# A change to a kernel

A Trainium2 kernel in Tile. Each change is traced through the code before it is run; then its result is given, and at the end why.

## The inputs

From the reference program:

~~~python
D_MODEL = 2048
BATCH = 1
SEQ = 512
DEPTH = 1
D_MIX = D_MODEL
D_RWKV = D_MIX // 2
RWKV_HEAD = 64
RWKV_HEADS = D_RWKV // RWKV_HEAD
D_POOL = D_MIX - D_RWKV
POOL_WINDOWS = (2, 4, 8, 16)
N_POOL_GROUPS = len(POOL_WINDOWS)
POOL_GROUP = D_POOL // N_POOL_GROUPS
DECAY_LORA = max(32, int(round(1.8 * D_RWKV ** 0.5 / 32)) * 32)
AAA_LORA = max(32, int(round(1.8 * D_RWKV ** 0.5 / 32)) * 32)
GATE_LORA = max(32, int(round(0.6 * D_RWKV ** 0.8 / 32)) * 32)
RWKV_SPLITS = (D_RWKV, 2 * D_RWKV, 3 * D_RWKV, 3 * D_RWKV + DECAY_LORA, 3 * D_RWKV + DECAY_LORA + AAA_LORA)
N_RWKV_COLS = 3 * D_RWKV + DECAY_LORA + AAA_LORA + GATE_LORA
D_IN = N_RWKV_COLS + D_POOL
D_FF = ((8 * D_MODEL // 3 + 255) // 256) * 256
CONV_WIDTH = 3
N_MOD = 6
RMS_EPS = 1e-6
GN_EPS = 64e-5
L2_EPS = 1e-12
kernel_name = 'hymba_rwkv7_pool_convffn_adaln'
_drawn_inputs = setup_inputs
def setup_inputs(seed: int = 0) -> dict:
    key = jax.random.key(seed)
    ks = jax.random.split(key, 27)
    L = DEPTH
    def nrm(k, shape, scale):
        return jax.random.normal(k, shape, jnp.float32) * scale
    ratio = jnp.arange(D_RWKV, dtype=jnp.float32) / (D_RWKV - 1)
    w0 = (-7.0 + 5.0 * ratio ** 0.85 + 0.5)[None, :] + nrm(ks[5], (L, D_RWKV), 0.1)
    return {
        'x': nrm(ks[0], (BATCH, SEQ, D_MODEL), 1.0),
        'c': nrm(ks[1], (BATCH, D_MODEL), 1.0),
        'w_ada': nrm(ks[2], (L, D_MODEL, N_MOD * D_MODEL), D_MODEL ** -0.5),
        'b_ada': nrm(ks[3], (L, N_MOD * D_MODEL), 0.01),
        'norm1_g': 1.0 + nrm(ks[4], (L, D_MODEL), 0.05),
        'w_in': nrm(ks[6], (L, D_MODEL, D_IN), D_MODEL ** -0.5),
        'mu_shift': jax.random.uniform(ks[7], (L, N_RWKV_COLS), jnp.float32),
        'w0': w0,
        'w2': nrm(ks[8], (L, DECAY_LORA, D_RWKV), 0.5 * DECAY_LORA ** -0.5),
        'a0': nrm(ks[9], (L, D_RWKV), 0.1),
        'a2': nrm(ks[10], (L, AAA_LORA, D_RWKV), AAA_LORA ** -0.5),
        'g2': nrm(ks[11], (L, GATE_LORA, D_RWKV), GATE_LORA ** -0.5),
        'k_k': 0.85 + nrm(ks[12], (L, D_RWKV), 0.05),
        'k_a': 1.0 + nrm(ks[13], (L, D_RWKV), 0.05),
        'r_k': nrm(ks[14], (L, RWKV_HEADS, RWKV_HEAD), 0.1),
        'ln_x_w': 1.0 + nrm(ks[15], (L, D_RWKV), 0.05),
        'ln_x_b': nrm(ks[16], (L, D_RWKV), 0.01),
        'pool_w': nrm(ks[17], (L, N_POOL_GROUPS, POOL_GROUP, POOL_GROUP), POOL_GROUP ** -0.5),
        'pool_b': nrm(ks[18], (L, N_POOL_GROUPS, POOL_GROUP), 0.01),
        'pool_scale': 1.0 + nrm(ks[19], (L, D_POOL), 0.05),
        'w_out': nrm(ks[20], (L, D_MIX, D_MODEL), D_MIX ** -0.5),
        'norm2_g': 1.0 + nrm(ks[21], (L, D_MODEL), 0.05),
        'w_up': nrm(ks[22], (L, D_MODEL, 2 * D_FF), D_MODEL ** -0.5),
        'conv_w': nrm(ks[23], (L, CONV_WIDTH, 2 * D_FF), CONV_WIDTH ** -0.5),
        'conv_b': nrm(ks[24], (L, 2 * D_FF), 0.01),
        'w_down': nrm(ks[25], (L, D_FF, D_MODEL), D_FF ** -0.5),
        'norm_f_g': 1.0 + nrm(ks[26], (D_MODEL,), 0.05),
    }
def setup_inputs(seed=0):
    import zlib
    import numpy as np
    out = dict(_drawn_inputs(seed))
    spreads = {}
    factors = {'b_ada': 3.512,
     'w2': 2.745,
     'a0': 5.366,
     'ln_x_w': 4.883,
     'ln_x_b': 46.041,
     'pool_b': 8.0,
     'pool_scale': 2.686,
     'conv_b': 8.0}
    for name, (base, spread) in spreads.items():
        noise = np.random.default_rng([zlib.crc32(name.encode()), seed]).standard_normal(out[name].shape)
        drawn = base * np.exp(spread * noise) if base else spread * noise
        out[name] = jnp.asarray(drawn.astype(out[name].dtype))
    for name, factor in factors.items():
        out[name] = (out[name] * factor).astype(out[name].dtype)
    return out
~~~

## The kernel

This version passes the check below. Parts that the changes do not touch are left out, as marked.

~~~python
from contextlib import ExitStack
import numpy as np
import concourse.bass as bass
import concourse.tile as tile
from concourse import mybir
from concourse._compat import with_exitstack
F32 = mybir.dt.float32
F32R = mybir.dt.float32r
BF16 = mybir.dt.bfloat16
AF = mybir.ActivationFunctionType
ALU = mybir.AluOpType
PSUM = bass.MemoryType.PSUM
P = 128
T = 512
D = 2048
KT = D // P
NF = 44
NP = 8
NC = 4
C = 64
NK = T // C
NQ = 4
WC = 512
NW = 10
NWF = 8
Q = float(np.exp(-0.5))
# ... lines 27 to 30 left out
for _name, _w in (
    ("b_ada", 96), ("n1", 16), ("n2", 16), ("nf", 16), ("mu", 27), ("w0", 8), ("a0", 8),
    ("kk", 8), ("ka", 8), ("rk", 8), ("lnw", 8), ("lnb", 8), ("pb", 8), ("psc", 8),
    ("cw", 264), ("cb", 88),
):
# ... lines 36 to 46 stand in the diff
    V, S, G, PE = nc.vector, nc.scalar, nc.gpsimd, nc.tensor
    cp = ctx.enter_context(tc.tile_pool(name="const", bufs=1))
    actp = ctx.enter_context(tc.tile_pool(name="act", bufs=1))
    wp = ctx.enter_context(tc.tile_pool(name="wts", bufs=2))
    vec = cp.tile([P, NCOL], F32, tag="vec", name="vec")
    nc.sync.dma_start(vec, a["vec"][:, :])
    cmat = cp.tile([P, 4, P], F32, tag="cmat", name="cmat")
    nc.sync.dma_start(cmat, a["cmat"][:, :, :])
    ident, bones, cent, ones = (cmat[:, i, :] for i in range(4))
    masks = cp.tile([P, 2, C], F32, tag="masks", name="masks")
# ... lines 57 to 67 stand in the diff
        return vec[:, COLS[name] + i : COLS[name] + i + 1]
    def cols(name, lo, hi):
        return vec[:, COLS[name] + lo : COLS[name] + hi]
    eps = cp.tile([P, 3], F32, tag="eps", name="eps")
# ... lines 72 to 74 left out
    drv = cp.tile([P, 27 + 8 + 8], F32, tag="drv", name="drv")
    V.tensor_scalar(drv[:, 0:27], cols("mu", 0, 27), -1.0, 1.0, op0=ALU.mult, op1=ALU.add)
    V.tensor_scalar(drv[:, 27:35], cols("ka", 0, 8), -1.0, 1.0, op0=ALU.mult, op1=ALU.add)
    V.tensor_mul(drv[:, 35:43], cols("pb", 0, 8), cols("psc", 0, 8))
    mod = cp.tile([P, 96], F32, tag="mod", name="mod")
    gsc1 = cp.tile([P, KT], F32, tag="gsc1", name="gsc1")
    gsc2 = cp.tile([P, KT], F32, tag="gsc2", name="gsc2")
# ... lines 82 to 93 stand in the diff
        PE.matmul(ps, wh, xl, start=False, stop=False)
        return PE.matmul(ps, wl, xh, start=False, stop=stop)
# ... lines 96 to 103 stand in the diff
        return last
    def slots(k, tag="a"):
        return (actp.tile([P, T], F32R, tag=f"{tag}h{k}", name=f"{tag}h{k}"),
                actp.tile([P, T], F32R, tag=f"{tag}l{k}", name=f"{tag}l{k}"))
    def split_act(k, src):
        hi, lo = slots(k)
        S.copy(hi, src)
        V.tensor_tensor(lo, src, hi[:, :].bitcast(F32), op=ALU.subtract)
        return hi, lo
    def modulate(hi, lo, tmp, x, rstd, scale, bias):
        V.scalar_tensor_tensor(tmp, x, scale, rstd, op0=ALU.mult, op1=ALU.mult)
        S.activation(hi, tmp, AF.Identity, bias=bias)
        V.scalar_tensor_tensor(lo, tmp, bias, hi.bitcast(F32), op0=ALU.add, op1=ALU.subtract)
    def rms_stats(ps, acts, start=True, stop=True):
# ... lines 118 to 130 left out
    cact = tc.dram_tile([1, D], F32, name="cact")
    mixd = [tc.dram_tile([P, T], F32, name=f"mixd{i}") for i in range(16)]
    first = {}
    p0ctx = ExitStack()
    p0 = p0ctx.enter_context(tc.tile_pool(name="p0", bufs=1))
    if True:
# ... lines 137 to 141 left out
        for i in range(8):
            xt = p0.tile([P, 2, T], F32, tag=f"x{i}", name=f"x{i}")
# ... lines 144 to 146 left out
        with tc.tile_pool(name="ps00", bufs=1, space=PSUM) as ps00:
            pst = ps00.tile([P, NC], F32, tag="st", name="pst")
            acc = p0.tile([P, T], F32, tag="sacc", name="sacc")
# ... lines 150 to 164 left out
        for k in range(KT):
            for part in (1, 0):
                j = part * 16 + k
                wa = p0.tile([P, D], F32, tag="wa", name="wa", bufs=4)
                nc.sync.dma_start(wa, a["ada1"][j, :, :])
                jk = p0.tile([P, D], BF16, tag="jk", name="jk", bufs=1)
# ... lines 171 to 174 left out
            V.tensor_add(mod[:, k : k + 1], mod[:, k : k + 1], col("b_ada", k))
            h = p0.tile([P, T], F32, tag="h", name="h", bufs=2)
            hi, lo = slots(k)
            modulate(hi[:, :], lo[:, :], h, xs[k], rstd, gsc1[:, k : k + 1], mod[:, k : k + 1])
            H.append((hi, lo))
            for i0 in range(0, 8, WC // P):
                wh, wl = split_weights(a["win0"][k, :, i0 * P : i0 * P + WC])
                for ii in range(WC // P):
                    sl = slice(ii * P, (ii + 1) * P)
                    mm3(pf[i0 + ii], wh[:, sl], wl[:, sl], *H[k], start=k == 0, stop=k == KT - 1)
        p0ctx.close()
        actx = ExitStack()
        ra = actx.enter_context(tc.tile_pool(name="ra", bufs=1))
        if True:
            def shift(ps, m, dst):
# ... lines 190 to 203 stand in the diff
                shift(pf[1 + i], 25 + i, t)
                S.activation(t, t, AF.Sigmoid)
                hi = ra.tile([P, T], F32R, tag=f"xgh{i}", name=f"xgh{i}")
                S.copy(hi, t)
                xgh.append(hi)
            xg1h, xg2 = xgh
# ... lines 210 to 252 stand in the diff
        return psa.tile([P, T], F32, tag="mm", name="mm", bufs=2)
    def batch():
        return psa.tile([P, 2, T], F32, tag="bt", name="bt", bufs=2)
    def chain():
        return psa.tile([P, 2, T], F32, tag="ch", name="ch")
    def win_tile(fi):
        ps = mmtile()
        project(ps, a["win1"][fi - 8, :, :], H)
# ... lines 261 to 287 stand in the diff
    def rows(t):
        return t[:, 0 : 2 * T].rearrange("p (s t) -> p s t", t=C)
    def lead(t):
        return t[:, 0 : 2 * NK * (C + 1)].rearrange("p (s t) -> p s t", t=C + 1)
    def flat(t):
        return t[:, 0 : 2 * T]
    def wide(ps):
# ... lines 295 to 301 stand in the diff
            lw = ra.tile([P, 3, P], F32, tag="lw", name="lw", bufs=2)
            nc.sync.dma_start(lw, a["lora"][2 * g + x, :, :, :])
            lws.append(lw)
        def c2(name, x):
            return col(name, 2 * g + x)
        psw, psal = batch(), batch()
        for x in range(2):
# ... lines 309 to 377 stand in the diff
            for i in range(4):
                o = 64 * s + 16 * i
# ... lines 380 to 406 stand in the diff
            pv = prod[:, 0 : s * n].rearrange("p (j t) -> p j t", j=s)
            yv = xyl[:, 1, 0:s, s + 1 : 16]
            V.tensor_tensor(pv, xyl[:, 1, 0:s, s : s + 1].to_broadcast([P, s, n]),
# ... lines 410 to 432 stand in the diff
                ps = batch()
                for c in range(NK):
                    for x, h in HEADS:
                        PE.matmul(cells(ps)[tk(x, h), x, c, :], slab(Y)[ty(h), x, c, :], slab(pm)[ty(h), x, c, :],
                                  start=True, stop=True)
# ... lines 438 to 444 stand in the diff
        Y = slab(Y)
        ps = batch()
        for c in range(NK):
# ... lines 448 to 463 stand in the diff
            for x, h in HEADS:
                PE.matmul(pc[tk(x, h), x, C : 2 * C], Y[ty(h), x, c, :], R[ty(h), x, :], start=True, stop=True)
            S.copy(ua[:, :, c, :], pc[:, :, C : 2 * C])
            if c == NK - 1:
                break
            f = [fdec[:, NK * x + c, :] for x in range(2)]
            if c:
                sf = ra.tile([P, 2, C], F32, tag="sf", name="sf", bufs=2)
# ... lines 472 to 481 stand in the diff
                if c:
# ... lines 483 to 492 stand in the diff
        ps = batch()
        with tc.issue_after(last.ins):
            for c in range(NK):
                for x, h in HEADS:
                    o = cells(ps)[HS[h], x, c, :]
                    PE.matmul(o, tv[tk(x, h), x, c, :], sk[tk(x, h), x, c, 1, :], start=c == 0, stop=False)
                for x, h in HEADS:
# ... lines 500 to 506 stand in the diff
            PE.matmul(pv[:, x, :], bones, two(rs)[:, x, :], start=True, stop=True)
        S.activation(flat(rs), wide(pv), AF.Ln, bias=eps[:, 1:2], scale=1.0 / 64)
        S.activation(flat(rs), flat(rs), AF.Exp, scale=-0.5)
        V.tensor_mul(flat(rs), flat(y), flat(rs))
        for x in range(2):
            S.activation(two(rs)[:, x, :], two(rs)[:, x, :], AF.Identity, bias=c2("lnb", x), scale=c2("lnw", x))
        V.tensor_add(flat(rs), flat(rs), flat(bv))
        pg = batch()
        for x in range(2):
            lw = lws[x]
            gw = ra.tile([P, 3, P], F32R, tag="gw", name="gw")
            S.copy(gw[:, 0:2, :], lw[:, 1:3, :])
            V.tensor_tensor(gw[:, 2, :], lw[:, 1, :], gw[:, 0, :].bitcast(F32), op=ALU.subtract)
            V.tensor_tensor(gw[32:64, 1, :], lw[32:64, 2, :], gw[32:64, 1, :].bitcast(F32), op=ALU.subtract)
            PE.matmul(pg[:, x, :], gw[:, 0, :], xg1h, start=True, stop=False)
            PE.matmul(pg[:, x, :], gw[:, 0, :], xg1l, start=False, stop=False)
            PE.matmul(pg[:, x, :], gw[:, 2, :], xg1h, start=False, stop=False)
# ... lines 524 to 534 stand in the diff
            nc.sync.dma_start(d, t)
            sp[p, i] = d
# ... lines 537 to 591 stand in the diff
        return
    rb = ctx.enter_context(tc.tile_pool(name="rb", bufs=1, reuse_waits="tile"))
    psm = ctx.enter_context(tc.tile_pool(name="psm", bufs=8, space=PSUM, reuse_waits="tile"))
# ... lines 595 to 597 left out
    def half(acts, hf):
        sl = slice(hf * HT, (hf + 1) * HT)
        return [(h[:, sl], l[:, sl]) for h, l in acts]
    def sumsq(acc, src, lo, hi, fresh):
# ... lines 602 to 609 left out
    def residual(f, ps, gate, acc, lo, hi, fresh):
        V.scalar_tensor_tensor(x2[f][:, lo:hi], ps, gate, x2[f][:, lo:hi], op0=ALU.mult, op1=ALU.add)
        sumsq(acc, x2[f][:, lo:hi], lo, hi, fresh)
# ... lines 613 to 620 left out
    def second_norm(hf, rstd, k):
        hs = slice(hf * HT, (hf + 1) * HT)
        t = rb.tile([P, T], F32, tag="h2", name="h2", bufs=2)[:, 0:HT]
        hi, lo = H2[k]
        modulate(hi[:, hs], lo[:, hs], t, x2[k][:, hs], rstd, gsc2[:, k : k + 1], mod[:, 48 + k : 49 + k])
    def up_first(hf, k):
        hs = slice(hf * HT, (hf + 1) * HT)
        wh, wl = split_weights(a["wup0"][k, :, :], G if hf == 0 and k % 2 else V)
        for i in range(4):
            sl = slice(i * P, (i + 1) * P)
# ... lines 631 to 654 stand in the diff
        residual(f, ps, mod[:, 32 + f : 33 + f], acc, hf * HT, (hf + 1) * HT, False)
    for f in range(NW, KT):
        out_half(0, f)
    for f in range(NW, KT):
        if f == NW + 1:
            dg = norm_rows(acc[:, 0:HT])
        if f == NW + 2:
            rstd0 = norm_bcast(dg)
        if f >= NW + 2:
            for k in range(3 * (f - NW - 2), 3 * (f - NW - 1)):
# ... lines 665 to 685 left out
    for i in range(4):
        t = slot(8 + i)
        nc.sync.dma_start(t, cact[0:1, i * T : (i + 1) * T].partition_broadcast(P))
        cbs.append(t)
    modg = cp.tile([P, 4, KT], F32, tag="modg", name="modg")
# ... lines 691 to 697 stand in the diff
                                       accum_out=modg[:, kq, j : j + 1])
    def up_tile(n):
        ps = bank()
        project(ps, a["wup"][n, :, :], H2)
        return ps
    def conv(ps, j, tag):
        y = rb.tile([P, T], F32, tag=tag, name=tag, bufs=2)
        S.activation(y, ps, AF.Identity, bias=col("cb", j), scale=col("cw", 176 + j))
        V.scalar_tensor_tensor(y[:, 1:T], ps[:, 0 : T - 1], col("cw", 88 + j), y[:, 1:T], op0=ALU.mult, op1=ALU.add)
        V.scalar_tensor_tensor(y[:, 2:T], ps[:, 0 : T - 2], col("cw", j), y[:, 2:T], op0=ALU.mult, op1=ALU.add)
        return y
    j0 = 0
    for gi, gn in enumerate(GROUPS):
        A = []
        for jj in range(gn):
# ... lines 713 to 716 left out
            after = V.tensor_mul(yv, yv, yg)
# ... lines 718 to 725 left out
            V.tensor_add(mod[:, 80:96], modg[:, 0, :], cols("b_ada", 80, 96))
# ... lines 727 to 732 left out
        else:
            acc = rb.tile([P, T], F32, tag="acc", name="acc")
# ... lines 735 to 764 left out
def pack(x, c, w_ada, b_ada, norm1_g, w_in, mu_shift, w0, w2, a0, a2, g2, k_k, k_a, r_k, ln_x_w, ln_x_b,
# ... lines 766 to 768 left out
    C = np.ascontiguousarray
# ... lines 770 to 776 left out
    put("b_ada", b_ada[0]); put("n1", norm1_g[0]); put("n2", norm2_g[0]); put("nf", norm_f_g)
    mu = np.zeros(27 * P, f)
    mu[: 3360] = A(mu_shift[0])
    mu[3360:3424] = np.tile(mu[3328:3360], 2)
    put("mu", mu)
    put("w0", w0[0]); put("a0", a0[0]); put("kk", k_k[0]); put("ka", k_a[0]); put("rk", A(r_k[0]).reshape(-1))
    put("lnw", ln_x_w[0]); put("lnb", ln_x_b[0]); put("pb", A(pool_b[0]).reshape(-1)); put("psc", pool_scale[0])
    put("cw", A(conv_w[0]).reshape(-1)); put("cb", conv_b[0])
    o["vec"] = vec
    o["c"] = A(c)
# ... lines 787 to 793 stand in the diff
        for i, n in enumerate("rkv"):
            starts[f"{n}{p}"] = i * 1024 + p * P
        starts[f"u{p}"] = 3360 + p * P
    blk = np.zeros((35, KT, P, P), f)
    for i, n in enumerate(WIN_ORDER):
        w = 32 if n == "T2" else P
        for c in range(3 if n == "T2" else 1):
            blk[i, :, :, c * w : c * w + w] = wi[:, starts[n] : starts[n] + w].reshape(KT, P, w)
    o["win0"] = C(blk[:8].transpose(1, 2, 0, 3)).reshape(KT, P, 8 * P)
    o["win1"] = C(blk[8:].transpose(0, 2, 1, 3)).reshape(27, P, KT * P)
# ... lines 804 to 806 left out
    o["wout"] = ftiles(C(A(w_out[0]).reshape(KT, P, D)[MIX_ORDER]).reshape(D, D))
# ... lines 808 to 819 left out
    i = np.arange(P)
    eye = np.eye(P, dtype=f)
    bo = (i[:, None] // 64 == i[None] // 64).astype(f)
    o["cmat"] = C(np.stack([eye, bo, eye - bo / f(64), np.ones((P, P), f)], 1))
    ti = (i % 64)[:, None]
    ss = np.arange(64)[None]
    o["mask2"] = C(np.stack([(ti < ss).astype(f), (ti <= ss).astype(f)], 1))
    ml = np.zeros((P, 2, 64), f)
    for n, kb in enumerate((4, 5)):
# ... lines 829 to 835 stand in the diff
    import concourse.bacc as bacc
    from concourse.bass_utils import run_bass_kernel_spmd
    arrays = pack(**inputs)
    nc = bacc.Bacc("TRN2", target_bir_lowering=False, num_devices=1)
    args = {
        n: nc.dram_tensor(n, v.shape, mybir.dt.from_np(v.dtype), kind="ExternalInput").ap()
        for n, v in arrays.items()
    }
    out = nc.dram_tensor("out", (P, KT, T), F32, kind="ExternalOutput").ap()
# ... lines 845 to 849 left out
~~~

## The check

Each version is built for the chip and then run in the instruction-level simulator with its race detector on. The run must end, and the outputs must be finite and agree with the reference within bounds. A version can fail by a data race, a semaphore race, a deadlock, NaN or inf, wrong values, a read of memory that it has not written, or a refusal by the build. The simulator fills memory that was never written with NaN and refuses most reads of bytes that still belong to an earlier tile. Tile gives a tile its slot at its first write; tiles of one tag take their slots in the order in which the code first writes them, while other ready work may be reordered; a deadlock over slots is found when the kernel is built.

## Change 1, to the kernel above

~~~diff
--- before.py
+++ after.py
@@ -36,11 +36,15 @@
     COLS[_name] = _n
     _n += _w
 NCOL = _n
+POOLS = (3, 1, 2, 0)
 WIN_ORDER = ["T0", "T1", "T2", "r0", "k0", "v0", "r1", "k1", "v1"]
-for _p in range(2, NP):
+for _p in range(2, 6):
     WIN_ORDER += [f"r{_p}", f"k{_p}", f"v{_p}"]
-WIN_ORDER += [f"u{_j}" for _j in (6, 7, 2, 3, 4, 5, 0, 1)]
-MIX_ORDER = [14, 15, 10, 11, 12, 13, 0, 1, 2, 3, 4, 5, 6, 7, 8, 9]
+WIN_ORDER += [f"u{2 * _g + _i}" for _g in POOLS for _i in range(2)]
+for _p in range(6, NP):
+    WIN_ORDER += [f"r{_p}", f"k{_p}", f"v{_p}"]
+MIX_ORDER = [8 + 2 * _g + _i for _g in POOLS for _i in range(2)] + [0, 1, 2, 3, 4, 5, 6, 7]
+NM = 14
 @with_exitstack
 def block_kernel(ctx, tc, a, out, stop=None, dbg=None):
     nc = tc.nc
@@ -57,11 +61,9 @@
     nc.sync.dma_start(masks, a["mask2"][:, :, :])
     mlev = cp.tile([P, 2, 64], F32, tag="mlev", name="mlev")
     nc.sync.dma_start(mlev, a["mlev"][:, :, :])
-    scanm = cp.tile([P, 2 * NK, C + 1], F32, tag="scanm", name="scanm")
+    scanm = cp.tile([P, 2 * NK, C + 1], BF16, tag="scanm", name="scanm")
     nc.gpsimd.memset(scanm, 1.0)
     nc.gpsimd.memset(scanm[:, :, 0:1], 0.0)
-    lanei = cp.tile([P, 16, 16], F32, tag="lanei", name="lanei")
-    nc.sync.dma_start(lanei, a["lanei"][:, :, :])
     prec = cp.tile([P, 16], F32, tag="prec", name="prec")
     nc.sync.dma_start(prec, a["prec"][:, :])
     def col(name, i):
@@ -82,12 +84,13 @@
     b1p = cp.tile([P, KT], F32, tag="b1p", name="b1p")
     V.tensor_scalar_add(b1p, cols("b_ada", 16, 32), 1.0)
     def split_weights(src, eng=V):
+        w = src.shape[-1]
         raw = wp.tile([P, WC], F32, tag="wraw", name="wraw", bufs=4)
-        nc.sync.dma_start(raw, src)
+        nc.sync.dma_start(raw[:, 0:w], src)
         hi = wp.tile([P, WC], F32R, tag="whi", name="whi", bufs=3)
-        S.copy(hi, raw)
+        S.copy(hi[:, 0:w], raw[:, 0:w])
         lo = wp.tile([P, WC], F32R, tag="wlo", name="wlo", bufs=3)
-        eng.tensor_tensor(lo, raw, hi[:, :].bitcast(F32), op=ALU.subtract)
+        eng.tensor_tensor(lo[:, 0:w], raw[:, 0:w], hi[:, 0:w].bitcast(F32), op=ALU.subtract)
         return hi, lo
     def mm3(ps, wh, wl, xh, xl, start, stop):
         PE.matmul(ps, wh, xh, start=start, stop=False)
@@ -96,8 +99,9 @@
     def project(ps, src, acts, start=True, stop=True, engs=(V,)):
         n = len(acts)
         for k0 in range(0, n, WC // P):
-            wh, wl = split_weights(src[:, k0 * P : k0 * P + WC], engs[k0 // 4 % len(engs)])
-            for kk in range(WC // P):
+            nk = min(WC // P, n - k0)
+            wh, wl = split_weights(src[:, k0 * P : (k0 + nk) * P], engs[k0 // 4 % len(engs)])
+            for kk in range(nk):
                 k = k0 + kk
                 sl = slice(kk * P, (kk + 1) * P)
                 last = mm3(ps, wh[:, sl], wl[:, sl], *acts[k], start=start and k == 0, stop=stop and k == n - 1)
@@ -190,14 +194,15 @@
                 S.activation(dst, ps, AF.Copy, scale=drv[:, m : m + 1])
                 V.scalar_tensor_tensor(dst[:, 1:T], ps[:, 0 : T - 1], col("mu", m), dst[:, 1:T],
                                        op0=ALU.mult, op1=ALU.add)
-            def quad_tile(name):
-                return ra.tile([P, 2 * (16 + T)], F32, tag="q4", name=name, bufs=12)
+            WID = {"EM": 2 * (16 + T), "EP": 2 * (16 + T), "K": 2 * (16 + T)}
+            def cell(tag, name):
+                return ra.tile([P, WID.get(tag, 2 * T)], F32, tag=tag, name=name)
             def two(t):
                 return t[:, 0 : 2 * T].rearrange("p (x t) -> p x t", x=2)
             xwa = ra.tile([P, T], F32, tag="xwa", name="xwa")
             shift(pf[0], 24, xwa)
             S.activation(xwa[0:64, :], xwa[0:64, :], AF.Tanh)
-            xg = two(quad_tile("xg"))
+            xg = two(cell("X", "xg"))
             xgh = []
             for i in range(2):
                 t = xg[:, i, :]
@@ -210,43 +215,45 @@
             xg1l = ra.tile([P, T], F32R, tag="xg1l", name="xg1l")
             V.tensor_tensor(xg1l, xg[:, 0, :], xg1h[:, :].bitcast(F32), op=ALU.subtract)
             V.tensor_tensor(xg2[64:96, :], xg[64:96, 1, :], xg2[64:96, :].bitcast(F32), op=ALU.subtract)
-            rkv0 = [quad_tile(n) for n in "rkv"]
+            RKV = ("R", "K", "V")
+            rkv0 = [cell(RKV[i], "rkv"[i]) for i in range(3)]
             for i, (t, x, m) in enumerate(((0, 0, 0), (1, 0, 8), (2, 0, 16), (0, 1, 1), (1, 1, 9))):
                 shift(pf[3 + i], m, two(rkv0[t])[:, x, :])
             ps0ctx.close()
     def load_pw(gi):
-        t = ra.tile([P, T], F32, tag="war", name="pw", bufs=3)
-        pw = t.rearrange("p (i d) -> p i d", i=2)
+        t = ra.tile([P, 2 * T], F32, tag="war", name="pw", bufs=2)
+        pw = t[:, 0:T].rearrange("p (i d) -> p i d", i=2)
         nc.sync.dma_start(pw, a["poolw"][gi, :, :, :])
         return pw
-    def padded(name):
-        return quad_tile(name).rearrange("p (x t) -> p x t", x=2)
-    def pool_front(gi, upad):
+    def padded(t):
+        return t.rearrange("p (x t) -> p x t", x=2)
+    def pool(gi):
         win = WINS[gi]
+        pw = load_pw(gi)
+        upad = padded(cell("K", "upad"))
+        V.memset(upad[:, :, 0:16], 0.0)
+        for i in range(2):
+            nc.sync.dma_start(upad[:, i, 16:], su[gi, i])
         cur, lo, step = upad, 1, 1
         while step < win:
-            nxt = padded("sw")
+            nxt = padded(cell("EP" if step in (1, 4) else "EM", "sw"))
             V.tensor_add(nxt[:, :, lo:], cur[:, :, lo:], cur[:, :, lo - step : 16 + T - step])
             cur = nxt
             step *= 2
             lo += step
-        z = two(quad_tile("z"))
+        z = two(cell("INV", "z"))
         V.scalar_tensor_tensor(z, cur[:, :, 16:], 1.0 / win, upad[:, :, 16:], op0=ALU.mult, op1=ALU.subtract)
         V.tensor_mul(z[:, :, 0:win], cur[:, :, 16 : 16 + win], prec[:, None, 0:win].to_broadcast([P, 2, win]))
-        V.tensor_sub(z[:, :, 0:win], z[:, :, 0:win], upad[:, :, 16 : 16 + win])
-        return z
-    def pool_back(gi, z, pw):
-        ps = batch()
-        mx = two(quad_tile("mxp"))
+        dve = V.tensor_sub(z[:, :, 0:win], z[:, :, 0:win], upad[:, :, 16 : 16 + win])
+        mx = two(cell("AL", "mxp"))
         for d in range(2):
+            ps = mmtile()
             for i in range(2):
-                PE.matmul(ps[:, d, :], pw[:, i, d * P : (d + 1) * P], z[:, i, :], start=i == 0, stop=i == 1)
+                pe = PE.matmul(ps, pw[:, i, d * P : (d + 1) * P], z[:, i, :], start=i == 0, stop=i == 1)
             j = gi * 2 + d
-            S.activation(mx[:, d, :], ps[:, d, :], AF.Identity, bias=drv[:, 35 + j : 36 + j], scale=col("psc", j))
-            if gi:
-                nc.sync.dma_start(mixd[8 + j], mx[:, d, :])
-            else:
-                last_mix.append(split_act(14 + d, mx[:, d, :]))
+            act = S.activation(mx[:, d, :], ps, AF.Identity, bias=drv[:, 35 + j : 36 + j], scale=col("psc", j))
+            nc.sync.dma_start(mixd[8 + j], mx[:, d, :])
+        return pe, act, dve
     psctx = ExitStack()
     psa = psctx.enter_context(tc.tile_pool(name="psa", bufs=1, space=PSUM))
     def mmtile():
@@ -261,27 +268,24 @@
         return ps
     HS = (slice(0, 64), slice(64, 128))
     HEADS = [(x, h) for h in range(2) for x in range(2)]
+    TURNS = [(x, h) for x in range(2) for h in range(2)]
     def tk(x, h):
         return HS[h if x == 0 else 1 - h]
     def ty(h):
         return HS[1 - h]
     sall = ra.tile([P, 2, NK, C], F32, tag="sall", name="sall")
     G.memset(sall, 0.0)
-    dx = tc.dram_tile([2, 2, C, 2 * NK, C], F32, name="dx")
-    for w in range(2):
-        nc.sync.dma_start(dx[w].rearrange("s i j t -> (s i) (j t)"), sall[:, :, :, :].rearrange("p x c t -> p (x c t)"))
     cq = [None]
-    modq = ra.tile([P, 4, 48], F32, tag="modq", name="modq")
+    modq = ra.tile([P, 2, 48], F32, tag="modq", name="modq")
     def ada_rest(n0, n1):
         for n in range(n0, n1):
             kq, j = divmod(n, 48)
             if j == 0:
-                cq[0] = ra.tile([P, T], F32, tag="cq", name="cq")
-                nc.sync.dma_start(cq[0], cact[0:1, kq * T : (kq + 1) * T].partition_broadcast(P))
-            wa = ra.tile([P, T], F32, tag="war", name="war", bufs=3)
+                cq[0] = ra.tile([P, 2 * T], F32, tag="cq", name="cq")
+                nc.sync.dma_start(cq[0], cact[0:1, kq * 2 * T : (kq + 1) * 2 * T].partition_broadcast(P))
+            wa = ra.tile([P, 2 * T], F32, tag="war", name="war", bufs=2)
             nc.sync.dma_start(wa, a["ada2"][kq, j, :, :])
-            jk = ra.tile([P, T], BF16, tag="jkr", name="jkr")
-            V.scalar_tensor_tensor(jk, wa, 1.0, cq[0], op0=ALU.mult, op1=ALU.mult,
+            V.scalar_tensor_tensor(wa, wa, 1.0, cq[0], op0=ALU.mult, op1=ALU.mult,
                                    accum_out=modq[:, kq, j : j + 1])
     def slab(t):
         return t[:, 0 : 2 * T].rearrange("p (x c t) -> p x c t", x=2, c=NK)
@@ -295,7 +299,7 @@
         return ps[:, :, :].rearrange("p x t -> p (x t)")
     def cells(ps):
         return ps[:, :, :].rearrange("p x (c t) -> p x c t", t=C)
-    def quad(g, rkv):
+    def front(g, rkv):
         r, k, v = rkv
         lws = []
         for x in range(2):
@@ -309,69 +313,78 @@
             for m in range(2):
                 PE.matmul(psw[HS[m], x, :], lws[x][0:64, 0, HS[m]], xwa[0:64, :], start=True, stop=True)
                 PE.matmul(psal[HS[m], x, :], lws[x][64:128, 0, HS[m]], xwa[64:128, :], start=True, stop=True)
-        sg = quad_tile("sg")
-        V.memset(lead(sg)[:, :, 0:1], 0.0)
+        sg = cell("EM", "sg")
         for x in range(2):
             S.activation(lead(sg)[:, NK * x : NK * x + NK, 1:], psw[:, x, :].rearrange("p (c t) -> p c t", t=C),
                          AF.Sigmoid, bias=c2("w0", x))
-        al = quad_tile("al")
-        for x in range(2):
-            S.activation(two(al)[:, x, :], psal[:, x, :], AF.Sigmoid, bias=c2("a0", x))
-        cs = quad_tile("cs")
+        V.memset(lead(sg)[:, :, 0:1], 0.0)
+        al = cell("AL", "al")
+        for x in range(2):
+            act = S.activation(two(al)[:, x, :], psal[:, x, :], AF.Sigmoid, bias=c2("a0", x))
+        with tc.issue_after(act.ins):
+            act = S.preload_act_table_set("natural_log_exp_and_others")
         n = 2 * NK * (C + 1)
-        V.tensor_tensor_scan(cs[:, 0:n], scanm[:, :, :].rearrange("p c t -> p (c t)"), sg[:, 0:n], 0.0,
+        V.tensor_tensor_scan(sg[:, 0:n], scanm[:, :, :].rearrange("p c t -> p (c t)"), sg[:, 0:n], 0.0,
                              op0=ALU.mult, op1=ALU.add)
+        cs = lead(sg)
         mid = ra.tile([P, 2 * NK, 1], F32, tag="mid", name="mid")
-        V.tensor_copy(mid, lead(cs)[:, :, C // 2 : C // 2 + 1])
-        V.tensor_sub(lead(cs), lead(cs), mid[:, :, :].to_broadcast([P, 2 * NK, C + 1]))
-        ep = quad_tile("ep")
-        S.activation(ep[:, 0:n], cs[:, 0:n], AF.Exp, scale=-Q)
-        em = quad_tile("em")
-        S.activation(em[:, 0:n], cs[:, 0:n], AF.Exp, scale=Q)
-        fdec = ra.tile([P, 2 * NK - 1, 1], F32, tag="fdec", name="fdec")
-        V.tensor_mul(fdec, lead(ep)[:, 0 : 2 * NK - 1, C : C + 1], lead(em)[:, 1 : 2 * NK, 0:1])
-        inv = quad_tile("inv")
+        V.tensor_copy(mid, cs[:, :, C // 2 : C // 2 + 1])
+        V.tensor_sub(cs, cs, mid[:, :, :].to_broadcast([P, 2 * NK, C + 1]))
+        ep = cell("EP", "ep")
+        em = sg
+        fdec = ra.tile([P, 2 * NK, 1], F32, tag="fdec", name="fdec", bufs=2)
+        with tc.issue_after(act.ins):
+            S.activation(ep[:, 0:n], sg[:, 0:n], AF.Exp, scale=-Q)
+            S.activation(em[:, 0:n], sg[:, 0:n], AF.Exp, scale=Q)
+        V.tensor_mul(fdec[:, 0 : 2 * NK - 1], lead(ep)[:, 0 : 2 * NK - 1, C : C + 1], lead(em)[:, 1 : 2 * NK, 0:1])
+        inv = cell("INV", "inv")
         psn = batch()
         for x in range(2):
             S.activation(two(inv)[:, x, :], two(k)[:, x, :], AF.Square, scale=c2("kk", x))
             PE.matmul(psn[:, x, :], bones, two(inv)[:, x, :], start=True, stop=True)
         V.tensor_scalar_max(flat(inv), wide(psn), 1e-24)
-        S.activation(flat(inv), flat(inv), AF.Ln)
-        S.activation(flat(inv), flat(inv), AF.Exp, scale=-0.5)
+        with tc.issue_after(act.ins):
+            S.activation(flat(inv), flat(inv), AF.Ln)
+            S.activation(flat(inv), flat(inv), AF.Exp, scale=-0.5)
         for x in range(2):
             V.scalar_tensor_tensor(two(inv)[:, x, :], two(k)[:, x, :], c2("kk", x), two(inv)[:, x, :],
                                    op0=ALU.mult, op1=ALU.mult)
+        return lws, al, ep, em, inv, fdec
+    def rest(g, rkv, fr):
+        r, k, v = rkv
+        lws, al, ep, em, inv, fdec = fr
+        def c2(name, x):
+            return col(name, 2 * g + x)
         ar = ra.tile([P, 2 * NK, 2, C], F32, tag="ar", name="ar")
         arx = ar[:, :, :, :].rearrange("p (x c) w t -> p x c w t", x=2)
         V.scalar_tensor_tensor(ar[:, :, 0, :], rows(inv), -1.0, lead(ep)[:, :, 0:C], op0=ALU.mult, op1=ALU.mult)
-        bt = quad_tile("bt_")
+        bt = inv
         V.tensor_mul(flat(bt), flat(inv), flat(al))
         V.tensor_mul(rows(bt), rows(bt), lead(em)[:, :, 1:])
         V.tensor_mul(ar[:, :, 1, :], rows(r), lead(ep)[:, :, 1:])
-        def scores(src):
+        def scores(src, t):
             out = ra.tile([P, 2, NK, 2, C], F32, tag=f"s{src}", name=f"s{src}")
-            t = slab(bt if src == "b" else kt)
             for hh in range(2):
                 ps = batch()
                 for c in range(4):
                     for x, h in HEADS:
-                        PE.matmul(ps[tk(x, h), x, 128 * c : 128 * c + 128], t[HS[h], x, 4 * hh + c, :],
+                        PE.matmul(ps[tk(x, h), x, 128 * c : 128 * c + 128], slab(t)[HS[h], x, 4 * hh + c, :],
                                   arx[HS[h], x, 4 * hh + c, :, :], start=True, stop=True)
                 V.tensor_tensor(out[:, :, 4 * hh : 4 * hh + 4, :, :].rearrange("p x c w t -> p x c (w t)"),
                                 ps[:, :, :].rearrange("p x (c u) -> p x c u", c=4),
                                 masks[:, :, :].rearrange("p w t -> p (w t)")[:, None, None, :].to_broadcast(
                                     [P, 2, 4, 2 * C]), op=ALU.mult)
             return out
-        def by_token(src, mat):
+        def by_token(tag, src, mat):
             ps = batch()
             for c in range(NK):
                 for x, h in HEADS:
                     PE.matmul(cells(ps)[tk(x, h), x, c, :], slab(src)[HS[h], x, c, :], mat[HS[h], HS[h]],
                               start=True, stop=True)
-            t = quad_tile("tok")
+            t = cell(tag, "tok" + tag)
             S.copy(flat(t), wide(ps))
             return slab(t)
-        sb = scores("b")
+        sb = scores("b", bt)
         dn = tc.dram_tile([2, 4, 2 * NK, 16, 16], F32, name=f"dn{g}")
         nts = sb[:, :, :, :, :].rearrange("p x c w t -> p (x c) w t")
         for s in range(2):
@@ -380,27 +393,48 @@
                 nc.sync.dma_start(dn[s, i].rearrange("j i t -> i j t"), nts[o : o + 16, :, 0, 16 * i : 16 * i + 16])
         nl = ra.tile([P, 16, 16], F32, tag="nl", name="nl")
         nc.sync.dma_start(nl, dn[:, :, :, :, :].rearrange("s i j a t -> (s i j) a t"))
-        k2 = quad_tile("k2")
+        X = cell("X", "X")
+        G.memset(flat(X), 0.0)
+        k2 = al
         for x in range(2):
             S.activation(two(k2)[:, x, :], two(al)[:, x, :], AF.Identity, bias=drv[:, 27 + 2 * g + x : 28 + 2 * g + x],
                          scale=c2("ka", x))
         V.tensor_mul(flat(k2), flat(k2), flat(k))
-        kt = quad_tile("kt_")
-        V.tensor_mul(rows(kt), rows(k2), lead(em)[:, :, 1:])
+        kt = em
+        ktv = kt[:, 0 : 2 * NK * (C + 1)].rearrange("p (s t) -> p s t", t=C + 1)
+        V.tensor_mul(ktv[:, :, 1:], rows(k2), lead(em)[:, :, 1:])
         for x in range(2):
             V.scalar_tensor_tensor(two(k2)[:, x, :], two(r)[:, x, :], c2("rk", x), two(k2)[:, x, :],
                                    op0=ALU.mult, op1=ALU.mult)
-        tb = by_token(bt, ident)
-        tkk = by_token(kt, ident)
-        tv = by_token(v, cent)
-        sk = scores("k")
+        tb = by_token("TB", bt, ident)
+        ktx = ktv.rearrange("p (x c) t -> p x c t", x=2)[:, :, :, 1:]
+        ps = batch()
+        for c in range(NK):
+            for x, h in HEADS:
+                PE.matmul(cells(ps)[tk(x, h), x, c, :], ktx[HS[h], x, c, :], ident[HS[h], HS[h]], start=True, stop=True)
+        tkk = cell("TK", "tokTK")
+        S.copy(flat(tkk), wide(ps))
+        tkk = slab(tkk)
+        tv = by_token("TV", v, cent)
+        sk = ra.tile([P, 2, NK, 2, C], F32, tag="sk", name="sk")
+        for hh in range(2):
+            ps = batch()
+            for c in range(4):
+                for x, h in HEADS:
+                    PE.matmul(ps[tk(x, h), x, 128 * c : 128 * c + 128], ktx[HS[h], x, 4 * hh + c, :],
+                              arx[HS[h], x, 4 * hh + c, :, :], start=True, stop=True)
+            V.tensor_tensor(sk[:, :, 4 * hh : 4 * hh + 4, :, :].rearrange("p x c w t -> p x c (w t)"),
+                            ps[:, :, :].rearrange("p x (c u) -> p x c u", c=4),
+                            masks[:, :, :].rearrange("p w t -> p (w t)")[:, None, None, :].to_broadcast(
+                                [P, 2, 4, 2 * C]), op=ALU.mult)
         psb = batch()
         for x in range(2):
             PE.matmul(psb[:, x, :], bones, two(k2)[:, x, :], start=True, stop=True)
-        bv = quad_tile("bv")
+        bv = v
         V.tensor_mul(flat(bv), wide(psb), flat(v))
         xyl = ra.tile([P, 2, 16, 16], F32, tag="xyl", name="xyl")
-        V.tensor_add(xyl[:, 1, :, :], nl, lanei)
+        V.tensor_copy(xyl[:, 1, :, :], nl)
+        V.memset(xyl[:, 1, :, :].rearrange("p a t -> p (a t)")[:, 0:256:17], 1.0)
         prod = ra.tile([P, 64], F32, tag="prod", name="prod")
         for s in range(1, 15):
             n = 15 - s
@@ -410,23 +444,27 @@
                             nl[:, s : s + 1, s + 1 : 16].to_broadcast([P, s, n]), op=ALU.mult)
             V.tensor_add(yv, yv, pv)
         V.tensor_copy(xyl[:, 0, :, :], xyl[:, 1, :, :].rearrange("p i j -> p j i"))
+        dxy = tc.dram_tile([P, 16, 16], F32, name=f"dxy{g}")
+        nc.sync.dma_start(dxy, xyl[:, 0, :, :])
         for s in range(2):
             for i in range(4):
                 o = 64 * s + 16 * i
-                e = slice(16 * i, 16 * i + 16)
-                nc.sync.dma_start(dx[0, s, e, :, e].rearrange("a j t -> j a t"), xyl[o : o + 16, 0, :, :])
-                nc.sync.dma_start(dx[1, 1 - s, e, 0:NK, e].rearrange("a j t -> j a t"), xyl[o : o + 8, 1, :, :])
-                nc.sync.dma_start(dx[1, s, e, NK:, e].rearrange("a j t -> j a t"), xyl[o + 8 : o + 16, 1, :, :])
-        X, Y = quad_tile("X"), quad_tile("Y")
-        for w, t in enumerate((X, Y)):
-            nc.sync.dma_start(flat(t), dx[w].rearrange("s i j t -> (s i) (j t)"))
+                nc.sync.dma_start(rows(X)[o : o + 16, :, 16 * i : 16 * i + 16],
+                                  dxy[o : o + 16].rearrange("j a t -> a j t"))
+        ps = batch()
+        for c in range(NK):
+            for x, h in HEADS:
+                PE.matmul(cells(ps)[ty(h), x, c, :], slab(X)[tk(x, h), x, c, :], ident[tk(x, h), tk(x, h)],
+                          start=True, stop=True)
+        Y = cell("Y", "Y")
+        S.copy(flat(Y), wide(ps))
         for lev in range(2):
             ps = batch()
             for c in range(NK):
                 for x, h in HEADS:
                     PE.matmul(cells(ps)[ty(h), x, c, :], sb[tk(x, h), x, c, 0, :], slab(X)[tk(x, h), x, c, :],
                               start=True, stop=True)
-            pm = quad_tile("pm")
+            pm = cell("PM", "pm")
             V.tensor_tensor(rows(pm), wide(ps).rearrange("p (s t) -> p s t", t=C),
                             mlev[:, lev : lev + 1, :].to_broadcast([P, 2 * NK, C]), op=ALU.mult)
             if lev == 0:
@@ -438,7 +476,7 @@
                 V.tensor_add(flat(X), flat(X), wide(ps))
             ps = batch()
             for c in range(NK):
-                for x, h in HEADS:
+                for x, h in TURNS:
                     PE.matmul(cells(ps)[ty(h), x, c, :], slab(pm)[ty(h), x, c, :], slab(Y)[ty(h), x, c, :],
                               start=True, stop=True)
             V.tensor_add(flat(Y), flat(Y), wide(ps))
@@ -448,16 +486,16 @@
             for x, h in HEADS:
                 PE.matmul(cells(ps)[ty(h), x, c, :], sk[tk(x, h), x, c, 0, :], tv[tk(x, h), x, c, :],
                           start=True, stop=True)
-        xv = quad_tile("xv")
+        xv = cell("PM", "xv")
         S.copy(flat(xv), wide(ps))
         xv = slab(xv)
-        ua = slab(quad_tile("ua"))
+        ua = slab(cell("X", "ua"))
         pc = chain()
         for c in range(NK):
             if c:
-                for x, h in HEADS:
+                for x, h in TURNS:
                     PE.matmul(pc[ty(h), x, 0:C], arx[HS[h], x, c, 0, :], sall[HS[h], x, c, :], start=True, stop=True)
-                R = ra.tile([P, 2, C], F32, tag="R", name="R", bufs=2)
+                R = ra.tile([P, 2, C], F32, tag="rc", name="rc", bufs=2)
                 V.tensor_add(R, pc[:, :, 0:C], xv[:, :, c, :])
             else:
                 R = xv[:, :, 0, :]
@@ -472,10 +510,10 @@
                 for x in range(2):
                     S.activation(sf[:, x, :], sall[:, x, c, :], AF.Copy, scale=f[x])
             for x, h in HEADS:
-                PE.matmul(pc[HS[h], x, 2 * C : 3 * C], tb[tk(x, h), x, c, :], ua[tk(x, h), x, c, :],
+                PE.matmul(pc[HS[h], x, 2 * C : 3 * C], tkk[tk(x, h), x, c, :], tv[tk(x, h), x, c, :],
                           start=True, stop=False)
             for x, h in HEADS:
-                last = PE.matmul(pc[HS[h], x, 2 * C : 3 * C], tkk[tk(x, h), x, c, :], tv[tk(x, h), x, c, :],
+                last = PE.matmul(pc[HS[h], x, 2 * C : 3 * C], tb[tk(x, h), x, c, :], ua[tk(x, h), x, c, :],
                                  start=False, stop=True)
             for x in range(2):
                 o = sall[:, x, c + 1, :]
@@ -483,10 +521,10 @@
                     V.scalar_tensor_tensor(o, pc[:, x, 2 * C : 3 * C], f[x], sf[:, x, :], op0=ALU.mult, op1=ALU.add)
                 else:
                     V.tensor_scalar_mul(o, pc[:, x, 2 * C : 3 * C], f[x])
-        y = quad_tile("y")
+        y = cell("TK", "y")
         ps = batch()
         for c in range(NK):
-            for x, h in HEADS:
+            for x, h in TURNS:
                 PE.matmul(cells(ps)[HS[h], x, c, :], sall[HS[h], x, c, :], arx[HS[h], x, c, 1, :],
                           start=True, stop=True)
         S.copy(flat(y), wide(ps))
@@ -500,7 +538,7 @@
                     o = cells(ps)[HS[h], x, c, :]
                     PE.matmul(o, ua[tk(x, h), x, c, :], sb[tk(x, h), x, c, 1, :], start=False, stop=c == NK - 1)
         V.tensor_add(flat(y), flat(y), wide(ps))
-        rs = quad_tile("rs")
+        rs = cell("TB", "rs")
         S.activation(flat(rs), flat(y), AF.Square)
         pv = batch()
         for x in range(2):
@@ -524,11 +562,14 @@
             PE.matmul(pg[:, x, :], gw[:, 1, :], xg2, start=False, stop=True)
         V.tensor_mul(flat(rs), flat(rs), wide(pg))
         for x in range(2):
-            nc.sync.dma_start(mixd[2 * g + x], two(rs)[:, x, :])
-    sp = {}
-    def win_pair(p):
+            if g < NQ - 1:
+                nc.sync.dma_start(mixd[2 * g + x], two(rs)[:, x, :])
+            else:
+                last_mix.append(split_act(NM + x, two(rs)[:, x, :]))
+    sp, su, last_mix = {}, {}, []
+    def win_pair(p, at):
         for i in range(3):
-            ps = win_tile(9 + 3 * (p - 2) + i)
+            ps = win_tile(at + i)
             t = ra.tile([P, T], F32, tag="spill", name="spill", bufs=2)
             shift(ps, 8 * i + p, t)
             d = tc.dram_tile([P, T], F32, name=f"sp{p}_{i}")
@@ -537,55 +578,62 @@
     def hp():
         return tc.high_priority(offset=100000)
     shift(win_tile(8), 17, two(rkv0[2])[:, 1, :])
-    rkv = rkv0
+    edge = []
     for g in range(NQ):
-        if g + 1 < NQ:
-            win_pair(2 * g + 2)
-            win_pair(2 * g + 3)
-        with hp():
+        if g < NQ - 1:
+            if g == 2:
+                for n, gi in enumerate(POOLS):
+                    for i in range(2):
+                        ps = win_tile(21 + 2 * n + i)
+                        t = ra.tile([P, T], F32, tag="spill", name="spill", bufs=2)
+                        S.copy(t, ps)
+                        d = tc.dram_tile([P, T], F32, name=f"su{gi}_{i}")
+                        nc.sync.dma_start(d, t)
+                        su[gi, i] = d
+            at = (9, 15, 29)[g]
+            win_pair(2 * g + 2, at)
+            win_pair(2 * g + 3, at + 3)
+        with hp(), ExitStack() as after:
+            for i in edge:
+                after.enter_context(tc.issue_after(i.ins))
+            rkv = rkv0
             if g:
-                rkv = [quad_tile(n) for n in "rkv"]
-                for i in range(3):
+                rkv = [cell(n, n.lower()) for n in RKV]
+                for i in (1, 0, 2):
                     for x in range(2):
                         nc.sync.dma_start(two(rkv[i])[:, x, :], sp[2 * g + x, i])
-            quad(g, rkv)
-        ada_rest(48 * g, 48 * g + 48)
-    last_mix = []
-    for n, gi in enumerate((3, 1, 2, 0)):
-        pw = load_pw(gi)
-        upad = padded("upad")
-        V.memset(upad[:, :, 0:16], 0.0)
-        for i in range(2):
-            ps = win_tile(27 + 2 * n + i)
-            S.copy(upad[:, i, 16:], ps)
-        if gi:
-            with hp():
-                pool_back(gi, pool_front(gi, upad), pw)
-    V.tensor_add(modq[:, 0, :], modq[:, 0, :], modq[:, 1, :])
-    V.tensor_add(modq[:, 2, :], modq[:, 2, :], modq[:, 3, :])
-    V.tensor_add(modq[:, 0, :], modq[:, 0, :], modq[:, 2, :])
-    V.tensor_add(mod[:, 32:80], modq[:, 0, :], cols("b_ada", 32, 80))
+            fr = front(g, rkv)
+        with hp():
+            rest(g, rkv, fr)
+            if g == 2:
+                for gi in POOLS:
+                    edge = pool(gi)
+        ada_rest(24 * g, 24 * g + 24)
+        if g == 2:
+            V.tensor_add(mod[:, 32:48], modq[:, 0, 0:16], modq[:, 1, 0:16])
+            V.tensor_add(mod[:, 32:48], mod[:, 32:48], cols("b_ada", 32, 48))
+    V.tensor_add(mod[:, 48:80], modq[:, 0, 16:48], modq[:, 1, 16:48])
+    V.tensor_add(mod[:, 48:80], mod[:, 48:80], cols("b_ada", 48, 80))
     V.scalar_tensor_tensor(gsc2, mod[:, 64:80], 1.0, cols("n2", 0, 16), op0=ALU.add, op1=ALU.mult)
     M = []
     def load_mix(i):
         t = wp.tile([P, WC], F32, tag="wraw", name="mxl", bufs=4)
         nc.sync.dma_start(t, mixd[MIX_ORDER[i]])
         M.append(split_act(i, t))
-    def out_block(f, k0):
-        return project(pss[f], a["wout"][f, :, k0 * P : (k0 + 4) * P], M[k0 : k0 + 4], start=k0 == 0, stop=k0 == KT - 4)
-    zs = pool_front(0, upad)
-    for i in range(4):
+    for i in range(NM):
         load_mix(i)
-    banks = [batch(), chain()]
-    pss = [t[:, i, :] for t in banks for i in range(2)]
-    for f in range(4):
-        last = out_block(f, 0)
-    with tc.issue_after(last.ins):
-        pool_back(0, zs, pw)
-    bank2 = batch()
-    pss += [mmtile(), mmtile(), bank2[:, 0, :], bank2[:, 1, :]]
-    for f in range(4, 8):
-        out_block(f, 0)
+    part = []
+    for f in range(NW):
+        if f % 2 == 0:
+            xt = two(cell("K" if f % 4 == 0 else "R", "xt"))
+            nc.sync.dma_start(xt, a["xT"][:, f : f + 2, :])
+        ps = mmtile()
+        project(ps, a["wout"][f, :, 0 : NM * P], M)
+        V.scalar_tensor_tensor(xt[:, f % 2, :], ps, mod[:, 32 + f : 33 + f], xt[:, f % 2, :], op0=ALU.mult, op1=ALU.add)
+        d = tc.dram_tile([P, T], F32, name=f"part{f}")
+        nc.sync.dma_start(d, xt[:, f % 2, :])
+        part.append(d)
+    M += last_mix
     psctx.close()
     actx.close()
     if stop == "A":
@@ -631,24 +679,14 @@
             mm3(ups[i][:, hs], wh[:, sl], wl[:, sl], H2[k][0][:, hs], H2[k][1][:, hs], start=k == 0, stop=k == KT - 1)
     acc = rb.tile([P, T], F32, tag="acc", name="acc")
     x2 = []
-    for k0 in range(4, KT, 4):
-        for i in range(k0, min(k0 + 4, KT - 2)):
-            load_mix(i)
-        if k0 == KT - 4:
-            M += last_mix
-        for f in range(8):
-            out_block(f, k0)
-            if k0 == 8:
-                for i in range(2):
-                    t = rb.tile([P, T], F32, tag=f"x2_{2 * f + i}", name=f"x2_{2 * f + i}")
-                    nc.sync.dma_start(t, a["xT"][:, 2 * f + i, :])
-                    x2.append(t)
-    for f in range(8):
-        residual(f, pss[f], mod[:, 32 + f : 33 + f], acc, 0, T, f == 0)
-    for f in range(8, NW):
+    for f in range(KT):
+        t = rb.tile([P, T], F32, tag=f"x2_{f}", name=f"x2_{f}")
+        nc.sync.dma_start(t, part[f] if f < NW else a["xT"][:, f, :])
+        x2.append(t)
+    for f in range(NW):
         ps = bank()
-        project(ps, a["wout"][f, :, :], M)
-        residual(f, ps, mod[:, 32 + f : 33 + f], acc, 0, T, False)
+        project(ps, a["wout"][f, :, NM * P :], M[NM:])
+        residual(f, ps, mod[:, 32 + f : 33 + f], acc, 0, T, f == 0)
     def out_half(hf, f, engs=(V,)):
         ps = bank()[:, 0:HT]
         project(ps, a["wout"][f, :, :], half(M, hf), engs=engs)
@@ -691,7 +729,7 @@
     def ada_gate2(j, after):
         for kq in range(4):
             wa = slot(12 + (4 * j + kq) % 4)
-            nc.sync.dma_start(wa, a["ada2"][kq, 48 + j, :, :])
+            nc.sync.dma_start(wa, a["ada3"][kq, j, :, :])
             jk = slot(24 + (4 * j + kq) % 2)
             with tc.issue_after(after.ins):
                 V.scalar_tensor_tensor(jk, wa, 1.0, cbs[kq], op0=ALU.mult, op1=ALU.mult,
@@ -787,7 +825,8 @@
     o["xT"] = C(A(x)[0].T.reshape(KT, P, T).transpose(1, 0, 2))
     wa = A(w_ada[0]).T.reshape(96, P, D)
     o["ada1"] = C(wa[:32])
-    o["ada2"] = C(wa[32:].reshape(64, P, 4, T).transpose(2, 0, 1, 3))
+    o["ada2"] = C(wa[32:80].reshape(48, P, 2, 2 * T).transpose(2, 0, 1, 3))
+    o["ada3"] = C(wa[80:].reshape(16, P, 4, T).transpose(2, 0, 1, 3))
     wi = A(w_in[0])
     starts = {"T0": 3072, "T1": 3200, "T2": 3328}
     for p in range(NP):
@@ -829,7 +868,6 @@
         tt = (i % 64)[:, None]
         ml[:, n] = ((tt >> kb) % 2 == 1) & ((ss >> kb) == (tt >> kb) - 1)
     o["mlev"] = ml
-    o["lanei"] = C(np.broadcast_to(np.eye(16, dtype=f), (P, 16, 16)))
     o["prec"] = C(np.broadcast_to(1.0 / np.arange(1, 17, dtype=f), (P, 16)))
     return o
 def kernel(**inputs):
~~~

### Trace

1. Inventory, in diff order.
 - `WIN_ORDER`, `MIX_ORDER`, `POOLS`, `NM`: tile orders. `scanm` becomes BF16; `lanei` goes.
 - `split_weights`, `project`: widths below 512.
 - `quad_tile` (tag `q4`, 12 slots) becomes `cell` with one slot per tag: X, R, K, V, EM, EP, AL, INV, TB, TK, TV, Y, PM.
 - `pool` runs inside group 2, through DRAM `su` and `mmtile`.
 - `ada_rest`: two halves of 1024. DRAM `dx` is replaced by `dxy` plus a PE transpose.
 - `quad` splits into `front` and `rest`; several tiles are updated in place. Some loops use `TURNS`; `tkk` and `tb` swap.
 - Output projection: 14 blocks into `part`, two after. `ada3` is added.

2. Indices. Nine entries come first, so r2..v5 are 9..20, u tiles 21..28, r6..v7 29..34: 35 in all, matching `np.zeros((35, ...))`. `(9, 15, 29)[g]` with `at + 3` gives 9, 12, 15, 18, 29, 32. `win_tile(21 + 2 * n + i)` walks POOLS order, the order of the u names. MIX_ORDER is 14,15,10,11,12,13,8,9,0..7; entries 0..13 are written by `pool` (`mixd[8 + j]`) and groups 0..2, and 14,15 are mixd 6,7, kept in `last_mix`. Consistent.

3. `project` with 14: k0=0,4,8 take four, k0=12 takes min(4,2)=2; stop falls on k=13. With two: 256 columns, k=0 start, k=1 stop. Only `0:w` of raw, hi and lo is written, and only those columns are read.

4. Does any one-slot tag get its next first write while an older tile has readers later in code?
 - X: `xg` finishes at `xg2`; `X` ends with level 1; `ua` follows, and its last reads precede the next group's memset.
 - PM: two `pm`, then `xv`. TB: `tb` is last read in the chain, before `rs`. TK: `tkk` likewise, before `y`; the late output loop reads `tv, sk, ua, sb` only.
 - K: k's last read is `V.tensor_mul(flat(k2), flat(k2), flat(k))`; `upad` comes after `rest(2)`, group 3's k after the pools, `xt` last.
 - INV, AL, EP, EM: pool tiles follow `rest(2)` and precede `front(3)`.
 No tag waits on its own future.

5. In-place updates. The scan writes `sg` from `sg`; column 0 is zeroed by `V.memset(lead(sg)[:, :, 0:1], 0.0)` before it. 16*65=1040 fits 1056. `bt = inv` is overwritten after `ar` read inv. `kt = em` is written after `bt` and `fdec` used em, and only at `1:`, where `ktx` reads. `bv = v` is overwritten after `tv`. `k2 = al` follows `bt`. `fdec` index reaches 8+6=14; entry 15 is neither written nor read. Each overwrite follows its last use.

6. Pool sums. Window 16: step 1 EP, 2 EM, 4 EP, 8 EM; source and destination always differ. Lower bounds written are 1, 3, 7, 15; reads start at `lo - step` = 0, 1, 3, 7. No unwritten column is read; WID gives 1056 = 2*528.

7. The inverse. `nl` is strictly upper triangular through the mask, so replacing the addition by `[0:256:17] = 1.0` gives 16 diagonal ones. X's sixteen-row DMAs place xyl[o+j, 0, a, t] at partition o+a, slot j, column 16i+t, as the old dx path did. The rest of X is zero by `G.memset(flat(X), 0.0)`. Y must be X transposed at `ty(h)`: the old code put x=0 at 1-s and x=1 at s; with tk = HS[h] or HS[1-h], both give HS[1-h]. The matmul of X[tk] with ident[tk, tk] yields that transpose, with matching start partitions.

8. PSUM row tiles. In the Y transpose, bank x=0 half 1-h comes only from row tile HS[h], bank x=1 half 1-h only from HS[1-h]. TURNS puts the two heads of one bank back to back, but in different halves (`[ty(h), x, ...]` or `[HS[h], x, ...]`). The Trainium skill's PSUM page reports the collision measured per bank and 32-partition quadrant, with other quadrants clean; it also quotes a stricter sentence for row tiles in one bank. HEADS already leaves one matmul between such pairs, so overlap there is not new.

9. The swap: could a start=True matmul clear bits between `tkk` (start) and `tb` (start=False)? All three column ranges of `pc` share bank x. `tkk` no longer depends on `ua` by data, so could it run before the C:2C matmul? `S.copy(ua..., pc[:, :, C : 2 * C])` reads the same bank on another engine, and Tile serialises same-bank accesses of two engines; PE pairs in a bank keep queue order. So `tkk` follows the copy. Within the four `tkk` matmuls, each (x, HS[h]) is its own bank and half, so no start clears another's bits. Next trip's start waits on `sall`, read from 2C:3C. The swap holds.

10. PSUM space: mm 2 + bt 2*2 + ch 2 = 8 banks, unchanged.

11. SBUF with ra open, bytes per partition. cell tags 10*4096+3*4224=53632; xwa, xgh, xg1l 8192; sall 4096; modq 384; cq 4096; war 8192; lw 3072; mid 64; fdec 128; ar, sb, sk 24576; nl 1024; xyl 2048; prod 256; sf and rc 2048; gw 1536; spill 4096: 117440. Activations 65536, weights 20480, visible const about 8672. Total 212128 against about 212,800, so about 700 remain. Const lines left out could hold more; no overflow is shown.

12. adaLN. 48 columns times two halves of 1024 match `(2, 48, P, 1024)`; cq reloads at n=48, the start of group 2. After n=71, j 0..23 of half 1 exist, so `mod[:, 32:48]` reads written data; 48:80 waits for n=95. `ada3[kq, j]` is (4, 16, P, 512), matching `cbs`. `wa` is overwritten elementwise by its own product.

13. Projection. `xt` loads pairs f, f+1 (last 8, 9); `part[f]` holds x + gate*first 14; `residual` adds gate*last two, fresh at f=0. M has 14+2=16 for `out_half`. `split_act(NM + x, ...)` reuses slots 14,15 after every `win_tile` read of H; `load_mix` needs nothing from group 3.

14. `issue_after` edges point to earlier instructions in code (pool's last PE, ACT and DVE), so no cycle. `S.preload_act_table_set` is a builder call the printed lines do not define; its use with `.ins` has the usual form.

15. Weighing: no certain fault was found. The riskiest new access is the early-ready `tkk` start matmul in the chain bank, closed by the `S.copy(ua...)` on the same bank; next comes the tight space of step 11. The forecast is that the version passes, with a space refusal as the main residual.

Verdict before the run: it passes the check (chance of passing: 77 in 100).

### Result

The version passed the check. It also gave the right result on a Trainium2 chip.

## Why change 1 passed

A near version failed with a data race:

~~~text
PsumBankConflict: PSUM bank conflict (core 0): PE WRITE(ch_2128) and the earlier PE WRITE(ch_2128) both use PSUM bank 7, partitions 64-95, and nothing orders them: the earlier instruction is PE instruction #992 and engine PE is only synchronized with PE instructions through #987. PSUM collision: two Tensor Engine matmuls from different row tiles (stationary operands at SBUF partitions 64 and 0, tiling mode 64x64) write the same PSUM bank quadrant (partitions 64-127 and 64-127) without ordering. The PE array runs different row tiles of one tiling mode concurrently; on trn2 this is NRT error 1004 (PSUM_COLLISION) at 4 or more fp32 columns per matmul and silently wrong sums at 1-2 columns.
[cut]
~~~

From that version to this one (the hunks that bear on the fault; one other is left out):

~~~diff
--- before.py
+++ after.py
@@ -482,15 +482,22 @@
             V.tensor_add(flat(Y), flat(Y), wide(ps))
         Y = slab(Y)
+        ps = batch()
+        for c in range(NK):
+            for x, h in HEADS:
+                PE.matmul(cells(ps)[ty(h), x, c, :], sk[tk(x, h), x, c, 0, :], tv[tk(x, h), x, c, :],
+                          start=True, stop=True)
+        xv = cell("PM", "xv")
+        S.copy(flat(xv), wide(ps))
+        xv = slab(xv)
         ua = slab(cell("X", "ua"))
         pc = chain()
         for c in range(NK):
-            for x, h in HEADS:
-                PE.matmul(pc[ty(h), x, 0:C], sk[tk(x, h), x, c, 0, :], tv[tk(x, h), x, c, :],
-                          start=True, stop=c == 0)
             if c:
                 for x, h in TURNS:
-                    PE.matmul(pc[ty(h), x, 0:C], arx[HS[h], x, c, 0, :], sall[HS[h], x, c, :], start=False, stop=True)
-            R = ra.tile([P, 2, C], F32, tag="rc", name="rc", bufs=2)
-            S.copy(R, pc[:, :, 0:C])
+                    PE.matmul(pc[ty(h), x, 0:C], arx[HS[h], x, c, 0, :], sall[HS[h], x, c, :], start=True, stop=True)
+                R = ra.tile([P, 2, C], F32, tag="rc", name="rc", bufs=2)
+                V.tensor_add(R, pc[:, :, 0:C], xv[:, :, c, :])
+            else:
+                R = xv[:, :, 0, :]
             for x, h in HEADS:
                 PE.matmul(pc[tk(x, h), x, C : 2 * C], Y[ty(h), x, c, :], R[ty(h), x, :], start=True, stop=True)
@@ -498,15 +505,28 @@
             if c == NK - 1:
                 break
-            o = slice(2 * C, 3 * C)
+            f = [fdec[:, NK * x + c, :] for x in range(2)]
             if c:
-                for x, h in TURNS:
-                    PE.matmul(pc[HS[h], x, o], ident[HS[h], HS[h]], sall[HS[h], x, c, :], start=True, stop=False)
+                sf = ra.tile([P, 2, C], F32, tag="sf", name="sf", bufs=2)
+                for x in range(2):
+                    S.activation(sf[:, x, :], sall[:, x, c, :], AF.Copy, scale=f[x])
             for x, h in HEADS:
-                PE.matmul(pc[HS[h], x, o], tkk[tk(x, h), x, c, :], tv[tk(x, h), x, c, :], start=c == 0, stop=False)
+                PE.matmul(pc[HS[h], x, 2 * C : 3 * C], tkk[tk(x, h), x, c, :], tv[tk(x, h), x, c, :],
+                          start=True, stop=False)
             for x, h in HEADS:
-                last = PE.matmul(pc[HS[h], x, o], tb[tk(x, h), x, c, :], ua[tk(x, h), x, c, :], start=False, stop=True)
-            V.tensor_tensor(sall[:, :, c + 1, :], pc[:, :, o],
-                            fdec[:, :, :].rearrange("p (x c) o -> p x c o", x=2)[:, :, c, :].to_broadcast([P, 2, C]),
-                            op=ALU.mult)
+                last = PE.matmul(pc[HS[h], x, 2 * C : 3 * C], tb[tk(x, h), x, c, :], ua[tk(x, h), x, c, :],
+                                 start=False, stop=True)
+            for x in range(2):
+                o = sall[:, x, c + 1, :]
+                if c:
+                    V.scalar_tensor_tensor(o, pc[:, x, 2 * C : 3 * C], f[x], sf[:, x, :], op0=ALU.mult, op1=ALU.add)
+                else:
+                    V.tensor_scalar_mul(o, pc[:, x, 2 * C : 3 * C], f[x])
+        y = cell("TK", "y")
+        ps = batch()
+        for c in range(NK):
+            for x, h in TURNS:
+                PE.matmul(cells(ps)[HS[h], x, c, :], sall[HS[h], x, c, :], arx[HS[h], x, c, 1, :],
+                          start=True, stop=True)
+        S.copy(flat(y), wide(ps))
         ps = batch()
         with tc.issue_after(last.ins):
@@ -515,13 +535,10 @@
                     o = cells(ps)[HS[h], x, c, :]
                     PE.matmul(o, tv[tk(x, h), x, c, :], sk[tk(x, h), x, c, 1, :], start=c == 0, stop=False)
-                if c:
-                    for x, h in TURNS:
-                        o = cells(ps)[HS[h], x, c, :]
-                        PE.matmul(o, sall[HS[h], x, c, :], arx[HS[h], x, c, 1, :], start=False, stop=False)
                 for x, h in HEADS:
                     o = cells(ps)[HS[h], x, c, :]
                     PE.matmul(o, ua[tk(x, h), x, c, :], sb[tk(x, h), x, c, 1, :], start=False, stop=c == NK - 1)
-        rs = cell("PM", "rs")
-        S.activation(flat(rs), wide(ps), AF.Square)
+        V.tensor_add(flat(y), flat(y), wide(ps))
+        rs = cell("TB", "rs")
+        S.activation(flat(rs), flat(y), AF.Square)
         pv = batch()
         for x in range(2):
~~~

The easiest place to break is the chain tile `pc`, where `0:C`, `C : 2 * C` and `2 * C : 3 * C` of one x share a bank. The rule, from the message and the PSUM skill page: unordered matmuls from different row tiles of one tiling mode must not write one bank quadrant.

For x=1, `tk(x, h)` is `HS[1 - h]`. The near version put `sk[tk(x, h), ...]` and then `arx[HS[h], ...]` into the same `pc[ty(h), x, 0:C]`, and `ident[HS[h], HS[h]]` and then `tkk[tk(x, h), ...]` into the same `pc[HS[h], x, o]`, with no read between. For x=1 each pair can be row tiles 64 then 0 on partitions 64-127, as reported. The message does not say which; in the code `sk` then `arx` comes first.

Here `xv` gets the `sk` product through its own `batch()`, so `0:C` takes only `arx`. `sf` replaces the `ident` matmul, and `y` gets the `sall` product in another bank. The remaining accumulating pair, `tkk` then `tb`, uses row tile `tk(x, h)` twice. Between groups, `V.tensor_add(R, ...)`, `S.copy(ua...)` and the writes of `sall` read `pc` first.

The trace in hindsight. The forecast was right. Step 9 decided most: `S.copy(ua...)` orders the early `tkk` matmul. Its "PE pairs in a bank keep queue order" is true but does not close the case alone: across row tiles of one tiling mode queue order does not protect a shared bank quadrant. The pair is safe because `tkk` and `tb` both use `tk(x, h)`, which no step says; step 8 looked at row tiles only for the transpose and the `TURNS` loops.

The space total of step 11 recounts to 212128, with about 700 left. The result settles its doubt about left-out constants, step 14's unprinted `preload_act_table_set`, and step 8's doubt about different halves of one bank.

To carry over. When 64-row matmuls are merged into one PSUM accumulation, compute the stationary start partition of each writer for every (x, h). Writers of one bank quadrant in one tiling mode need the same row tile, or something that orders them, such as an ordered read by another engine between them.
